# A change to a kernel

A Trainium2 kernel in Tile. Each change is traced through the code before it is run; then its result is given, and at the end why.

## The inputs

From the reference program:

~~~python
D_MODEL = 1024
BATCH = 1
SEQ = 512
DEPTH = 2
HEAD_DIM = 64
ATTN_HEADS = 8
ATTN_KV_HEADS = 2
ATTN_GROUP = ATTN_HEADS // ATTN_KV_HEADS
WINDOW = 128
ATTN_BLOCK = 128
ROPE_THETA = 10000.0
RET_HEADS = 4
RET_DK = 64
RET_DV = 64
RET_CHUNK = 128
GLA_HEADS = 4
GLA_DK = 32
GLA_DV = 64
GLA_CHUNK = 64
GLA_GATE_RANK = 16
GLA_GATE_NORMALIZER = 16.0
EPS = 1e-6
ATTN_W = ATTN_HEADS * HEAD_DIM
RET_W = RET_HEADS * RET_DV
GLA_W = GLA_HEADS * GLA_DV
D_MIX = ATTN_W + RET_W + GLA_W
IN_SIZES = (
    ATTN_HEADS * HEAD_DIM, ATTN_KV_HEADS * HEAD_DIM, ATTN_KV_HEADS * HEAD_DIM, ATTN_W,
    RET_HEADS * RET_DK, RET_HEADS * RET_DK, RET_HEADS * RET_DV, RET_W,
    GLA_HEADS * GLA_DK, GLA_HEADS * GLA_DK, GLA_HEADS * GLA_DV, GLA_W,
    GLA_GATE_RANK,
)
D_IN = sum(IN_SIZES)
IN_SPLITS = [int(s) for s in np.cumsum(IN_SIZES)[:-1]]
GRID_W = 64
CTX_LEN = 256
Q_BLOCK = 128
NEG_INF = -1e30
A_Q_HEADS = 8
A_KV_HEADS = 2
A_GROUP = A_Q_HEADS // A_KV_HEADS
B_HEADS = 8
def setup_inputs(seed=0):
    out = dict(first_inputs(seed))
    for name, value in second_inputs(seed + 1).items():
        if name != "x":
            out[name + "_2"] = value
    return out
def setup_inputs(seed=0):
    import zlib
    import numpy as np
    out = dict(_drawn_inputs(seed))
    spreads = {}
    factors = {'b_mod': 2.86,
     'pre_norm_gain': 3.553,
     'post_norm_gain': 6.371,
     'attn_sinks': 8.0,
     'gla_gate_b': 8.0,
     'gla_norm_gain': 8.0,
     'ev_sink_2': 8.0,
     'ev_q_norm_2': 6.237,
     'od_qk_norm_2': 8.0,
     'od_lambda_2': 8.0,
     'od_subln_2': 2.746}
    for name, (base, spread) in spreads.items():
        noise = np.random.default_rng([zlib.crc32(name.encode()), seed]).standard_normal(out[name].shape)
        drawn = base * np.exp(spread * noise) if base else spread * noise
        out[name] = __import__('jax').numpy.asarray(drawn.astype(out[name].dtype))
    for name, factor in factors.items():
        out[name] = (out[name] * factor).astype(out[name].dtype)
    return out
~~~

## The kernel

This version passes the check below. Parts that the changes do not touch are left out, as marked.

~~~python
import math
from contextlib import ExitStack
from functools import partial
import numpy as np
import concourse.bass as bass
import concourse.tile as tile
from concourse import mybir
from concourse._compat import with_exitstack
F32 = mybir.dt.float32
F32R = mybir.dt.float32r
I32 = mybir.dt.int32
U8 = mybir.dt.uint8
# ... lines 13 to 19 left out
S = 512
NT = S // 128
CL = 256
NCT = CL // 128
TK = S + CL
# ... lines 25 to 28 left out
O1 = dict(zip("aq ak av ag rq rk rv rg gq gk gv gg ga".split(),
# ... lines 30 to 35 left out
def heads(off, hs, rows, width=64):
    return np.concatenate([off + h * width + rows for h in hs])
def _block1_cols():
# ... lines 39 to 49 left out
    tm = [np.r_[o["gv"] + r(256), o["ga"] + r(16)], np.r_[o["rv"] + r(256), o["av"] + r(128)]]
# ... lines 51 to 67 left out
def _units(w, idx):
    k = w.shape[0] // 128
# ... lines 70 to 72 left out
def _modw(w):
    k, c = w.shape
# ... lines 75 to 77 left out
def _xt(x):
    return x.reshape(x.shape[-2], KD, 128).transpose(2, 1, 0)
# ... lines 80 to 88 left out
def _consts():
# ... lines 90 to 114 left out
    blk = np.zeros((128, 2), np.float32)
    blk[:64, 0] = 1
    blk[64:, 1] = 1
# ... lines 118 to 120 left out
    c["blk"] = np.c_[blk, blk4, np.ones((128, 1))].astype(np.float32)
# ... lines 122 to 129 left out
    ph = np.repeat([math.pi / 2, 0.0], 64).astype(np.float32)
    c["freq"] = np.c_[f, ph].astype(np.float32)
# ... lines 132 to 147 left out
class Net:
# ... lines 149 to 153 left out
        self.ps = p("psum", space=PSUM)
# ... lines 155 to 163 left out
    def tl(self, pool, shape, dt, tag, bufs):
        return pool.tile(shape, dt, tag=tag, bufs=bufs, name=self.name(tag))
    def pg(self, shape, dt=F32):
        return self.tl(self.sb, shape, dt, "pg", 10)
    def rp(self, shape, dt=F32):
        return self.tl(self.sb, shape, dt, "rp", 9)
    def sm(self, shape, dt=F32):
        return self.tl(self.sb, shape, dt, "sm", 24)
    def area(self, pool, name, **bufs):
        return lambda kind, shape, dt=F32: self.tl(pool, shape, dt, name + kind, bufs[kind])
    def bank(self, shape, tag="b"):
        return self.tl(self.ps, shape, F32, tag, 2)
# ... lines 176 to 181 left out
    def new_h(self, T, pool=None):
        if T == S:
            return tuple(self.tl(self.sb, [128, KD, T], F32R, t, 1) for t in ("hh", "hl"))
        t = self.tl(self.sb if pool is None else pool, [128, 2, KD, T], F32R, "hh" if pool is None else "hc", 1)
        return t[:, 0], t[:, 1]
    def const(self, name, shape, dt=F32, src=None):
        t = self.cp.tile(shape, dt, tag=name, name=name)
        self.nc.sync.dma_start(t, self.I[name] if src is None else src)
        return t
    def const_r(self, t, shape, name):
        r = self.cp.tile(shape, F32R, tag=name, name=name)
        self.nc.vector.tensor_copy(r, t)
        return r
    def scr(self, shape, name):
        return self.dr.tile(shape, F32, tag=name, name=name)
    def weave(self, *streams, until=False):
        live = [[g, n, 0] for g, n in streams]
        first, result = live[0], None
        while live:
            s = min(live, key=lambda s: s[2] / s[1])
            try:
                next(s[0])
                s[2] += 1
            except StopIteration as e:
                live.remove(s)
                if s is first:
                    result = e.value
                    if until:
                        break
            self.tick()
        return result
# ... lines 213 to 218 left out
    def tick(self):
        if self.bg is None:
            return
        self.due += self.rate
        while self.due >= 1 and self.bg is not None:
            self.due -= 1
            if next(self.bg, self) is self:
                self.bg = None
    def drain(self):
        if self.bg is not None:
# ... lines 229 to 233 left out
    def mm(self, out, lhsT, rhs, start, stop):
        self.nc.tensor.matmul(out, lhsT, rhs, start=start, stop=stop)
    def mms(self, out, pairs):
        for i, (a, b) in enumerate(pairs):
            self.mm(out, a, b, i == 0, i == len(pairs) - 1)
    def lo(self, out, src, hi, scale=1.0, eng="pool"):
        if scale == 1.0 and eng == "pool":
            self.nc.gpsimd.tensor_sub(out, src, hi)
        else:
            self.nc.vector.scalar_tensor_tensor(out, src, scale, hi, op0=ALU.mult, op1=ALU.subtract)
    def split(self, src, hi, lo, scale=1.0, eng="pool"):
        if scale == 1.0:
            self.nc.scalar.copy(hi, src)
# ... lines 247 to 251 left out
    def weights(self, src, n):
# ... lines 253 to 257 left out
        nc.scalar.copy(hi[:, :n], raw[:, :n])
# ... lines 259 to 262 left out
    def dense(self, src, h, T, ks=range(KD), tag="d"):
        hi, lo = self.weights(src, len(ks) * 128)
        ps = self.bank([128, T], tag)
        pairs = []
        for i, k in enumerate(ks):
            w = slice(i * 128, i * 128 + 128)
            pairs += [(hi[:, w], h[0][:, k, :]), (hi[:, w], h[1][:, k, :])]
        for i, k in enumerate(ks):
# ... lines 271 to 273 left out
    def dense_tok(self, src, h, T, n, per):
# ... lines 275 to 277 left out
        for k0 in range(0, KD, per):
            m = min(per, KD - k0)
            hi, lo = self.weights(src[:, k0:k0 + m, :].rearrange("p k c -> p (k c)"), m * n)
            for t in range(nt):
                tok = slice(t * 128, t * 128 + 128)
                for i in range(m):
                    w = slice(i * n, i * n + n)
                    k = k0 + i
                    self.mm(views[t], h[0][:, k, tok], hi[:, w], k == 0, False)
                    self.mm(views[t], h[1][:, k, tok], hi[:, w], False, False)
                    self.mm(views[t], h[0][:, k, tok], lo[:, w], False, k == KD - 1)
        return views
    def three(self, ps, w, hs):
        pairs = []
        for (wh, wl), (hh, hl) in zip(w, hs):
# ... lines 293 to 310 stand in the diff
        nc.gpsimd.tensor_tensor(r, ms, self.mhalf[:, None, :].to_broadcast([128, nt, n]), op=ALU.pow)
        return r
    def spread(self, cols, T, reps=None):
        nt = T // 128
        ps = self.bank([128, T])
        if reps is None:
            src = lambda t: cols[:, t, :].to_broadcast([128, 128])
        else:
            n = 128 // reps
            rep = self.rp([128, nt, n, reps])
            self.nc.vector.tensor_copy(rep, cols[:, :, :, None].to_broadcast([128, nt, n, reps]))
            src = lambda t: rep[:, t].rearrange("p a b -> p (a b)")
        for t in range(nt):
            self.nc.tensor.transpose(ps[:, t * 128:t * 128 + 128], src(t), self.ident)
        return ps
    def square(self, x, T):
        sq = self.rp([128, T])
        self.nc.scalar.activation(sq, x, AF.Square)
        return sq
    def square_sums(self, xs, T):
        out = []
        for i, x in enumerate(xs):
# ... lines 333 to 338 left out
    def rstd(self, sq, T, width=D):
        r = self.spread(self.rstd_cols(sq, T, None, width), T)
        o = self.rp([128, T])
        self.nc.scalar.copy(o, r)
# ... lines 343 to 351 left out
    def prenorm_steps(self, x, T, gain, shift, pool=None):
        nc = self.nc
        n = x.shape[1]
        r = self.rstd(self.square_sums([x[:, k, :] for k in range(n)], T), T)
        h = self.new_h(T, pool)
        for k in range(n):
            t = self.rp([128, T])
            nc.vector.scalar_tensor_tensor(t, x[:, k, :], gain[:, k:k + 1], r, op0=ALU.mult, op1=ALU.mult)
            if k % 2:
                nc.scalar.activation(h[0][:, k, :], t, AF.Identity, bias=shift[:, k:k + 1])
                nc.vector.scalar_tensor_tensor(h[1][:, k, :], t, shift[:, k:k + 1], h[0][:, k, :],
                                               op0=ALU.add, op1=ALU.subtract)
# ... lines 364 to 378 left out
    def boundary(self, y, ysq, xsrc, gain, nxt, xdst):
        nc = self.nc
        with self.phase("x") as ph:
            x = ph.tile([128, KD, S], F32, name=self.name("x"))
# ... lines 383 to 385 left out
            if y is not None:
                yield from self.postnorm_steps(x, y, ysq, S, gain)
            if xdst is not None:
# ... lines 389 to 391 left out
            if nxt is not None:
                return (yield from self.prenorm_steps(x, S, *nxt))
    def proj(self, f, ps, y, sq, T, first=True, last=True):
        nc = self.nc
        dst = y[f // 4][:, f % 4, :]
        if first:
            nc.scalar.copy(dst, ps)
        else:
            nc.vector.tensor_add(dst, ps, dst)
        if not last:
            return None
        if sq is None:
            return self.square(dst, T)
        t = self.square(dst, T)
        nc.gpsimd.tensor_add(sq, sq, t)
        return sq
    def silu_vec(self, src, name):
        nc = self.nc
        v = self.const(name, [128, KD], src=src)
        t = self.sm([128, KD])
        nc.scalar.activation(t, v, AF.Tanh, scale=0.5)
        nc.vector.scalar_tensor_tensor(t, t, 1.0, v, op0=ALU.add, op1=ALU.mult)
        nc.vector.tensor_scalar(v, t, 0.5, None, op0=ALU.mult)
        return v
    def mods_new(self, bias, groups, vecs, name):
        cp = self.common
        outs = [cp.tile([128, n * KD], F32, tag=f"{name}{i}", name=f"{name}{i}") for i, (_, n) in enumerate(vecs)]
        b = cp.tile([128, groups * KD], F32, tag=name + "b", name=name + "b")
        self.nc.sync.dma_start(b, bias)
        return outs, b, vecs
    def mods(self, m, wsrc, groups):
        nc = self.nc
        outs, b, vecs = m
        for g in groups:
            use = [i for i, (_, n) in enumerate(vecs) if g < n]
            for half in range(2):
                acc = {i: self.tl(self.sb, [128, 512], F32, "wm", 2) for i in use}
                for k in range(KD):
# ... lines 430 to 432 left out
                    for i in use:
# ... lines 434 to 436 left out
                        else:
                            nc.vector.scalar_tensor_tensor(acc[i], raw, v, acc[i], op0=ALU.mult, op1=ALU.add)
                for i in use:
                    ps = self.bank([128, 4])
                    for f in range(4):
                        self.mm(ps[:, f:f + 1], acc[i][:, f * 128:f * 128 + 128], self.ones_col, True, True)
                    w = slice(g * KD + half * 4, g * KD + half * 4 + 4)
                    nc.vector.tensor_add(outs[i][:, w], ps, b[:, w])
    def gain1(self, gain, scale, name):
        t = self.common.tile([128, KD], F32, tag=name, name=name)
        self.nc.vector.scalar_tensor_tensor(t, scale, 1.0, gain, op0=ALU.add, op1=ALU.mult)
# ... lines 448 to 452 left out
    def rope(self, f1, f2, tab, T, scale=1.0):
        nc = self.nc
        out = []
        if tab is None:
# ... lines 457 to 477 left out
    def rope_both(self, x, tab, T):
        nc = self.nc
        hi, m = self.rp([128, T], F32R), self.rp([128, T])
        if tab is None:
# ... lines 482 to 492 left out
    def put(self, dst, src):
        self.nc.sync.dma_start(dst, src if src.dtype == F32 else src.bitcast(F32))
    def get(self, dst, src):
        self.nc.sync.dma_start(dst.bitcast(F32), src)
    def q_put(self, scr, pieces, h0, n=4, r=32):
        for xi, parts in enumerate(pieces):
            for hl, t in enumerate(parts):
                o = hl * 2 * r + xi * r
                self.put(scr[o:o + r, h0:h0 + n, :].rearrange("r h t -> h r t"), t)
    def k_put(self, scr, pieces, h0, c0, T, n=4):
        for xi, parts in enumerate(pieces):
            for hl, t in enumerate(parts):
                dst = scr[hl, xi * 32:xi * 32 + 32, h0:h0 + n, c0:c0 + T]
                self.put(dst.rearrange("r h t -> h r t"), t)
    def k_put_both(self, scr, parts, c0, T):
        for hl, t in enumerate(parts):
            for xi in range(2):
                dst = scr[hl, xi * 32:xi * 32 + 32, 0:2, c0:c0 + T]
                self.put(dst.rearrange("r h t -> h r t"), t[xi * 64:xi * 64 + 64])
    def k_get(self, at, scr, h, c0, T):
        out = []
        for hl in range(2):
            t = at("k", [128, T], F32R)
            for d in range(2):
                self.get(t[d * 64:d * 64 + 64], scr[hl, :, h, c0:c0 + T])
            out.append(t)
        return out
    def q_get(self, at, scr, h, T):
        t = at("q", [128, T], F32R)
        self.get(t, scr[:, h, :])
        return t
    def vsplit(self, ps, heads):
        t = self.tl(self.vp, [128, heads, 2, 64], F32R, f"v{heads}", 4)
# ... lines 526 to 532 stand in the diff
        nm = self.sm([128, n])
        sums = self.sm([128, n, 2])
        if packed:
            nc.vector.reduce_max(nm, sp, axis=AX.X, negate=True)
            if sink is not None:
                nc.vector.scalar_tensor_tensor(nm, sink, -1.0, nm, op0=ALU.mult, op1=ALU.min)
        P = []
        for m in range(n):
            s = sp[:, m, :] if packed else sp[m]()
            c = nm[:, m:m + 1]
            if not packed:
                nc.vector.reduce_max(c, s, axis=AX.X, negate=True)
                if sink is not None:
                    nc.vector.scalar_tensor_tensor(c, sink[:, m:m + 1], -1.0, c, op0=ALU.mult, op1=ALU.min)
            p = at("p", [128, s.shape[-1]])
            nc.scalar.activation(p, s, AF.Exp, bias=c, accum_out=sums[:, m, 0:1])
            P.append(p)
        r = self.sm([128, n])
        if sink is not None:
            nc.vector.tensor_add(nm, nm, sink)
            nc.scalar.activation(sums[:, :, 1], nm, AF.Exp)
            nc.vector.tensor_add(r, sums[:, :, 0], sums[:, :, 1])
# ... lines 555 to 564 stand in the diff
        o = self.bank([128, n], "d")
        for kt, key in kts:
            pt = self.bank([128, n])
            for m in range(len(P)):
                nc.tensor.transpose(pt[:, m * 128:m * 128 + 128], P[m][:, kt * 128:kt * 128 + 128], self.ident)
            hl = self.pg([128, n], F32R), self.pg([128, n], F32R)
            self.split_ps(pt, *hl)
            vs = vpairs(key)
# ... lines 573 to 590 stand in the diff
        nc.scalar.activation(t, ps, AF.Tanh, scale=0.5)
        nc.vector.scalar_tensor_tensor(t, t, 1.0, ps, op0=ALU.add, op1=ALU.mult)
        return t
    def headnorm(self, o, gain=None):
        nc = self.nc
        cols = self.rstd_cols([self.square(x, S) for x in o], S, self.blk[:, 0:2], 64)
        for i, x in enumerate(o):
            r = self.spread(cols[:, :, 2 * i:2 * i + 2], S, 64)
            if gain is None:
# ... lines 600 to 602 left out
    def split_o(self, o, T, pool=None):
# ... lines 604 to 607 left out
    def out_proj(self, wsrc, h, T, out=None):
        y, sq = self.oy(T), None
# ... lines 610 to 614 left out
    def result(self, g):
        return self.weave((g, 1))
    def angles(self):
        nc, I = self.nc, self.I
        new = lambda dt=F32: self.pg([128, S], dt)
        pi_ = new(I32)
        nc.sync.dma_start(pi_, I["positions"].to_broadcast([128, S]))
# ... lines 622 to 627 left out
        for unit, bits, parts in ((two_pi * 4096, 7, 5), (two_pi, 8, 4)):
# ... lines 629 to 632 left out
            for i in range(parts):
# ... lines 634 to 636 left out
                nc.vector.scalar_tensor_tensor(a, k, -c, a, op0=ALU.mult, op1=ALU.add)
        nc.vector.tensor_scalar(a, a, fr[:, 1:2], None, op0=ALU.add)
# ... lines 639 to 647 left out
    def load_angles(self, tab):
        out = []
        for i, t in enumerate(tab):
# ... lines 651 to 662 left out
    def gla(self, q, k, gv, ga, l, o, ph):
        nc = self.nc
        gw, gb = self.gw[l], self.gb[l]
        lg = self.bank([128, NT, 128])
        for t in range(NT):
            self.mm(lg[:, t, :], ga[:, t * 128:t * 128 + 128], gw, True, False)
            self.mm(lg[:, t, :], self.ones_row, gb, False, True)
        e = self.pg([128, NT, 128])
# ... lines 671 to 673 left out
        nc.vector.scalar_tensor_tensor(e, lg, 0.0, e, op0=ALU.min, op1=ALU.subtract)
        la = [self.tl(ph, [128, NT, 128], F32R, f"la{i}", 1) for i in range(2)]
        self.split(e, *la, 1.0 / 16.0)
        acc = self.tl(self.sb, [128, 4, S], F32, "oy", 2)
        A = [acc[:, t, :].rearrange("p (h i) -> p h i", h=4) for t in range(NT)]
        for t in range(NT):
            nc.gpsimd.memset(A[t], 0.0)
        HT = 2
        qblk = [[self.tl(ph, [128, HT, 4, 128], F32R, f"qb{i}{j}", 1) for i in range(2)] for j in range(2)]
# ... lines 683 to 686 left out
        tot = self.sm([128, 2])
        fx = self.tl(ph, [128, 2, 128], F32, "fx", 1)
        def factors(p):
            f = self.tl(ph, [128, NT, 3, 128], F32, "f", 2)
# ... lines 691 to 705 left out
        def level(zk, zq):
            kh, kl = self.pg([128, N2], F32R), self.pg([128, N2], F32R)
            self.split(zk, kh, kl)
            qb = qblk[count[0] % 2]
            count[0] += 1
            for h in range(4):
# ... lines 712 to 714 left out
                else:
                    nc.scalar.copy(qb[0][r, :, h, :], v4(zq[r]))
                self.lo(qb[1][r, :, h, :], v4(zq[r]), qb[0][r, :, h, :], eng="dve" if h % 2 else "pool")
            return kh, kl, qb
        def pair(lv, jk, jq):
            kh, kl, qb = lv
# ... lines 721 to 723 left out
            self.mms(fl(ps), [(kh[:, c], fl(qb[0][:, jq])), (kh[:, c], fl(qb[1][:, jq])), (kl[:, c], fl(qb[0][:, jq]))])
            return ps
        def prod(parts):
            z = self.pg([128, N2])
# ... lines 728 to 733 left out
        for lvl in (7, 0, 1, 2, 3, 4, 5, 6):
            if lvl < 7 and lvl % 3 == 0:
                f = factors(lvl // 3)
            m = self.gla_mask[:, lvl, None, :].to_broadcast([128, 4, 128])
            for t0 in range(0, NT, HT):
# ... lines 739 to 755 left out
        for jt in range(NT):
            for i0 in range(jt - jt % 2, NT, 2):
                its = range(max(i0, jt), i0 + 2)
                n = len(its) * 128
                hl = [self.tl(ph, [128, 4, n], F32R, "A", 2) for _ in range(2)]
                for x, it in enumerate(its):
# ... lines 762 to 768 left out
                for h in range(4):
                    v = gv[jt][:, h].rearrange("p a d -> p (a d)")
                    for i in range(2):
                        self.mm(acc[h // 2][:, h % 2, q0:q0 + n], v, hl[i][:, h, :],
                                jt == 0 and i0 == 0 and i == 0, jt == NT - 1 and i == 1)
                yield
        for h in range(4):
            self.halves(acc[h // 2][:, h % 2, :], [(o[h // 2][64 * (h % 2):64 * (h % 2) + 64], lambda a: a)], S)
    def retention(self, at, qscr, kscr, rv, o):
        nc = self.nc
        for h in range(4):
            q, k = self.q_get(at, qscr, h, S), self.k_get(at, kscr, h, 0, S)
# ... lines 781 to 783 left out
            for jt in range(NT):
# ... lines 785 to 788 left out
                p = self.pg([128, n])
                nc.vector.tensor_tensor(p, ps, dec[:, :n], op=ALU.mult)
                hi, lo = self.pg([128, n], F32R), self.pg([128, n], F32R)
                self.split(p, hi, lo)
                w = rv[jt][:, h].rearrange("p a d -> p (a d)")
                self.mm(acc[:, jt * 128:], w, hi, jt == 0, False)
                self.mm(acc[:, jt * 128:], w, lo, False, jt == NT - 1)
            self.halves(acc, [(o[h // 2][64 * (h % 2):64 * (h % 2) + 64], lambda a: a)], S)
            yield
    def window1(self, at, qscr, kscr, av, sink, o):
        for g in range(2):
            kh, kl = self.k_get(at, kscr, g, 0, S)
            q = [self.q_get(at, qscr, 4 * g + m, S) for m in range(4)]
            for b in range(NT):
                sp = self.wide().rearrange("p a (c n) -> p (a c) n", c=2)
                k0 = max(b - 1, 0) * 128
                kc = slice(k0, k0 + 256)
                for m in range(4):
                    qq = q[m][:, b * 128:b * 128 + 128]
# ... lines 808 to 817 stand in the diff
        fm = lambda i, tag="d": self.dense(I["w_in"][l, i].rearrange("p k c -> p (k c)"), h, S, tag=tag)
        ob = self.tl(self.sb, [128, 4, S], F32, "oy", 2)
        og, orr = [ob[:, 2], ob[:, 3]], [ob[:, 0], ob[:, 1]]
        rq, rk = self.scr([128, 4, S], f"rq{l}"), self.scr([2, 64, 4, S], f"rk{l}")
        aq, ak = self.scr([128, 8, S], f"aq{l}"), self.scr([2, 64, 2, S], f"ak{l}")
        gates = self.scr([128, KD, S], f"gate{l}")
        rv, av = [], []
        def project():
            tab = self.load_angles(self.rtab)
            self.q_put(rq, self.rope(partial(fm, 2), partial(fm, 3), tab, S), 0)
            yield
            self.k_put(rk, self.rope(partial(fm, 4), partial(fm, 5), tab, S), 0, 0, S)
# ... lines 830 to 833 left out
            for g in range(2):
                self.q_put(aq, self.rope(partial(fm, 7 + 2 * g), partial(fm, 8 + 2 * g), tab, S, 0.125), 4 * g)
# ... lines 836 to 843 left out
        with self.phase("gla") as ph:
            q, k = (self.tl(ph, [128, S], F32, "q", 2) for _ in range(2))
            nc.scalar.activation(q, fm(0), AF.Copy, scale=32 ** -0.5)
            nc.scalar.copy(k, fm(1))
            gv, ga = [], []
            for v in self.dense_tok(I["w_tok_a"][l], h, S, 272, 3):
                gv.append(self.vsplit(v[:, 0:256], 4))
                t = self.sm([128, 16])
                nc.scalar.copy(t, v[:, 256:272])
                ga.append(t)
            gt = self.bank([16, S])
            for t in range(NT):
                nc.tensor.transpose(gt[:, t * 128:t * 128 + 128], ga[t], self.ident)
            gaT = self.pg([16, S])
            nc.scalar.copy(gaT, gt)
            self.weave((self.gla(q, k, gv, gaT, l, og, ph), 22), (project(), 14))
        self.headnorm(og, self.gla_gain[:, l:l + 1])
        oa = self.tl(self.sb, [128, 4, S], F32, "oy", 2)
        with self.phase("mix") as ph:
            ra = self.area(ph, "r", k=4, q=4)
            wa = self.area(ph, "w", k=3, q=7, p=12)
            self.weave((self.retention(ra, rq, rk, rv, orr), 4),
# ... lines 866 to 868 left out
        with self.phase("gate") as ph:
            for k in (6, 7, 4, 5, 0, 1, 2, 3):
                g = self.tl(ph, [128, S], F32, "g", 4)
# ... lines 872 to 876 left out
    def setup(self):
# ... lines 878 to 880 left out
        self.blk = self.const("blk", [128, 7])
        self.ones_col = self.blk[:, 6:7]
# ... lines 883 to 892 left out
    def setup1(self):
# ... lines 894 to 896 left out
        for p in range(2):
            t = self.pg([128, 4, 128])
# ... lines 899 to 901 left out
        for p in range(3):
            t = self.pg([128, 3, 128])
            nc.sync.dma_start(t, I["gla_w"][:, 3 * p:3 * p + 3])
            nc.vector.tensor_copy(self.gla_w[:, 3 * p:3 * p + 3], t)
        t = self.pg([128, 2, 256])
        nc.sync.dma_start(t, I["amask"])
        self.amask = self.const_r(t, [128, 2, 256], "amask_r")
        self.sink1 = self.const("sink1", [128, 16], src=I["attn_sinks"].to_broadcast([128, 16]))
# ... lines 910 to 920 left out
    def setup2(self):
        nc, I = self.nc, self.I
        self.cp = self.common
        t = self.pg([128, 384])
        nc.sync.dma_start(t, I["bmask"])
        self.bmask = self.const_r(t, [128, 384], "bmask_r")
        self.sink2 = self.const("sink2", [128, 8], src=I["ev_sink"].to_broadcast([128, 8]))
# ... lines 928 to 932 left out
        lp = self.pg([128, 4, 64])
        nc.sync.dma_start(lp, I["od_lambda"].to_broadcast([128, 256]))
        pr = self.pg([128, 2, 64])
        nc.vector.tensor_tensor(pr, lp[:, 0::2, :], lp[:, 1::2, :], op=ALU.mult)
        sm = self.sm([128, 2])
        nc.vector.reduce_sum(sm, pr, axis=AX.X)
        nc.scalar.activation(sm, sm, AF.Exp)
        self.lam = self.cp.tile([128, 1], F32, name="lam")
        nc.vector.tensor_sub(self.lam, sm[:, 0:1], sm[:, 1:2])
        nc.vector.tensor_scalar(self.lam, self.lam, LAM_INIT, None, op0=ALU.add)
        self.eka = self.scr([2, 64, 2, TK], "eka")
        self.ekn = self.scr([2, 64, 8, TK], "ekn")
        self.ekp = self.scr([2, 32, TK], "ekp")
        self.evb = self.scr([128, TK // 128, 8, 128], "evb")
        self.okc = self.scr([2, 64, 2, TK], "okc")
        self.okd = self.scr([2, 64, 8, TK], "okd")
        self.ovc = self.scr([128, TK // 128, 2, 128], "ovc")
        self.ovd = self.scr([128, TK // 128, 2, 4, 128], "ovd")
    def vtrans(self, ps, T):
        nc = self.nc
        v = self.rp([128, T])
        nc.scalar.copy(v, ps)
# ... lines 955 to 964 left out
    def latent(self, fs, T, gains):
        nc = self.nc
        xs = []
        for f in fs:
            x = self.rp([128, T])
            nc.scalar.copy(x, f())
# ... lines 971 to 973 left out
        for i, (x, g) in enumerate(zip(xs, gains)):
# ... lines 975 to 979 left out
    def even_project(self, h, T, c0, rope):
# ... lines 981 to 984 left out
        sc = dict(q=self.scr([128, 8, T], "eq" + tag), qn=self.scr([128, 8, T], "eqn" + tag),
                  qp=self.scr([64, 8, T], "eqp" + tag))
        va = []
        def window():
# ... lines 989 to 991 left out
            for g in range(2):
                self.q_put(sc["q"], self.rope(partial(fm, 1 + 2 * g), partial(fm, 2 + 2 * g), tab, T, 0.125), 4 * g)
# ... lines 994 to 996 left out
        def latent():
            (ck,) = self.latent([partial(fm, 6)], T, [self.mla_gain[:, 2:3]])
            hi, lo = self.weights(I["ev_w_ukv"], 1024)
            for i in range(4):
# ... lines 1001 to 1004 left out
                for hl, p in enumerate(parts):
# ... lines 1006 to 1029 left out
            for hl, p in enumerate((hi, lo)):
                self.put(self.ekp[hl, :, c0:c0 + T], p)
            yield
            cq = self.latent([partial(fm, 7), partial(fm, 8)], T, [self.mla_gain[:, 0:1], self.mla_gain[:, 1:2]])
# ... lines 1034 to 1040 left out
            for i in range(4):
                parts = self.rp([128, T], F32R), self.rp([128, T])
                self.split_ps(up(*w, i), *parts, sb)
                for hl, p in enumerate(parts):
                    self.put(sc["qn"][hl * 64:hl * 64 + 64, 2 * i:2 * i + 2, :].rearrange("r h t -> h r t"), p)
            yield
            w = self.weights(src[:, 1024:], 512)
            self.q_put(sc["qp"], self.rope(partial(up, *w, 0), partial(up, *w, 1), tab, T, sb), 0, 8, 16)
            yield
        return sc, va, window, latent
    def even_window(self, at, qs, va, vac, o):
        for g in range(2):
            kh, kl = self.k_get(at, self.eka, g, 0, TK)
            q = [self.q_get(at, qs, 4 * g + m, S) for m in range(4)]
            for b in range(NT):
                t0, t1 = max(b - 1, 0), min(b + 1, NT - 1)
                n = (t1 - t0 + 1) * 128
                loc = slice(CL + t0 * 128, CL + t0 * 128 + n)
                mask = self.bmask[:, 128 if b == 0 else 0:][:, :n]
                def score(m):
                    w = self.wide()
                    qq = q[m][:, b * 128:b * 128 + 128]
                    self.mms(w[:, 0, 512 - n:], [(qq, kh[:, loc]), (qq, kl[:, loc]), (self.ident_r, mask)])
# ... lines 1064 to 1073 stand in the diff
            kh, kl = self.k_get(at, self.eka, g, 0, CL)
            q = [self.q_get(at, qs, 4 * g + m, CL) for m in range(4)]
            for b in range(NCT):
                sp = self.wide().rearrange("p a (c n) -> p (a c) n", c=2)
                for m in range(4):
# ... lines 1079 to 1088 stand in the diff
        for c in range(0, K, 512):
            e = min(c + 512, K)
            self.mms(w[:, c // 512, :e - c], [(q, k[:, c:e]) for q, k in pairs])
        return w.rearrange("p a c -> p (a c)")[:, :K]
    def even_latent(self, at, sc, T, K, o):
        nt = T // 128
        kp = at("kp", [128, K], F32R)
        for i in range(4):
            self.get(kp[32 * i:32 * i + 32], self.ekp[i // 2, :, :K])
        for hd in range(8):
            kh, kl = self.k_get(at, self.ekn, hd, 0, K)
            qn = self.q_get(at, sc["qn"], hd, T)
            qp = at("q", [128, T], F32R)
            for d in range(2):
                self.get(qp[d * 64:d * 64 + 64], sc["qp"][:, hd, :])
            v = at("v", [128, K // 128, 128], F32R)
            self.get(v, self.evb[:, :K // 128, hd, :])
            def score(t):
                tok = slice(t * 128, t * 128 + 128)
# ... lines 1108 to 1116 stand in the diff
        xs, sq = [], []
        for f in fs:
            x = self.rp([128, T])
# ... lines 1120 to 1127 stand in the diff
    def qknorm_both(self, ps, T, gain):
        nc = self.nc
        nt = T // 128
        x = self.rp([128, T])
        nc.scalar.copy(x, ps)
        cols = self.rstd_cols([self.square(x, T)], T, self.blkk, 64)
        rep = self.rp([128, nt, 2, 2, 32])
        for i in range(2):
            nc.vector.tensor_copy(rep[:, :, i], cols[:, :, :, None].to_broadcast([128, nt, 2, 32]))
# ... lines 1137 to 1141 left out
    def odd_project(self, h, T, c0, rope):
# ... lines 1143 to 1147 left out
        sc = dict(c=self.scr([128, 8, T], "oqc"), d=self.scr([128, 8, T], "oqd")) if rope else None
        def diff(i):
            self.k_put(self.okd, self.rope(partial(fm, 1 + 2 * i), partial(fm, 2 + 2 * i), tab, T), 4 * i, c0, T)
            yield
            if rope:
                self.q_put(sc["d"], self.rope(partial(fm, 5 + 2 * i), partial(fm, 6 + 2 * i), tab, T, 0.125), 4 * i)
                yield
            for t, v in enumerate(self.dense_tok(I["od_w_tok"][i], h, T, 320, 3)):
                hl = self.rp([128, 2, 2, 128], F32R)
                src = v[:, 0:256].rearrange("p (h d) -> p h d", h=2)
                self.split_ps(src, hl[:, 0], hl[:, 1])
                self.put(self.ovd[:, c0 // 128 + t, :, 2 * i:2 * i + 2, :].rearrange("p a h d -> p a (h d)"),
                         hl.rearrange("p a h d -> p a (h d)"))
                vc = self.rp([128, 2, 64], F32R)
                self.split_ps(v[:, 256:320], vc[:, 0], vc[:, 1])
                self.put(self.ovc[:, c0 // 128 + t, i, :], vc.rearrange("p a d -> p (a d)"))
            yield
        def gqa():
            self.k_put_both(self.okc, self.rope_both(self.qknorm_both(fm(0), T, g[:, 4:5]), tab, T), c0, T)
            yield
            if rope:
                for i in range(2):
                    n = self.qknorm([partial(fm, 9 + 2 * i), partial(fm, 10 + 2 * i)], T, [g[:, 0:1], g[:, 1:2]])
# ... lines 1171 to 1190 stand in the diff
            k = [self.k_get(at, self.okd, 2 * h + j, 0, TK) for j in range(2)]
            q = [self.q_get(at, qs, 2 * h + j, S) for j in range(2)]
            v = [at("v", [128, TK // 128, 128], F32R) for _ in range(2)]
# ... lines 1194 to 1212 stand in the diff
    def ffn(self, l, h, T, hid_new):
        nc, I = self.nc, self.I
        wi, wo = I["ffn_w_in"], I["ffn_w_out"]
        y, sq = self.oy(T), None
        for gi, (j0, n) in enumerate(HGROUPS):
            hid = hid_new()
            for j in range(n):
                g = self.silu2(self.dense(wi[l, j0 + j].rearrange("p k c -> p (k c)"), h, T, tag="d"), T)
                pu = self.dense(wi[l, NFH + j0 + j].rearrange("p k c -> p (k c)"), h, T, tag="b")
# ... lines 1222 to 1229 left out
    def mods2(self, l, m, mc):
# ... lines 1231 to 1239 left out
        return pack(m, 6, "x"), pack(mc, mc.shape[1] // KD, "y")
    def run(self):
# ... lines 1242 to 1260 left out
        with self.phase("c2") as self.c2:
# ... lines 1262 to 1265 left out
            with self.phase("evp") as self.vp:
                with self.phase("ctx") as ph:
                    y, sq = self.result(self.out_proj(I["w_out"][1], h, S))
                    hc = self.prenorm(xc, CL, *mc[0], pool=ph)
                    scc, vac, winc, latc = self.even_project(hc, CL, 0, False)
                    h = self.weave((self.boundary(y, sq, x1, self.post_mod1(1), m[0], x2), 18),
                                   (self.chain(winc(), latc()), 8))
                oc = self.oy(CL)
                sc, va, win, lat = self.even_project(h, S, CL, True)
                with self.phase("ctxa") as ph:
                    at = self.area(ph, "c", kp=1, k=4, q=8, v=2, p=8)
                    self.weave((self.chain(self.even_ctx_window(at, scc["q"], vac, oc[0]),
                                           self.even_latent(at, scc, CL, CL, oc[1])), 20),
# ... lines 1279 to 1285 stand in the diff
                    yc, sqc = yield from self.out_proj(I["ev_w_out"], self.split_o(oc, CL, cf), CL)
                    self.postnorm(xc, yc, sqc, CL, mc[1])
                    hc = self.prenorm(xc, CL, *mc[2], pool=cf)
                    yield
                    def hid():
                        t = self.tl(cf, [128, 2, KD, CL], F32R, "hid", 1)
                        return t[:, 0], t[:, 1]
                    yc, sqc = yield from self.ffn(0, hc, CL, hid)
                    self.postnorm(xc, yc, sqc, CL, mc[3])
                rest = context()
                with self.phase("lat") as ph:
                    at = self.area(ph, "e", kp=1, k=2, q=2, v=1, p=4)
                    self.weave((self.even_latent(at, sc, S, TK, o[1]), 16), (rest, 45), until=True)
                y, sq = self.result(self.out_proj(I["ev_w_out"], self.split_o(o, S), S))
                h = self.weave((self.boundary(y, sq, x2, m[1], m[2], x3), 18), (rest, 12))
            self.background(self.mods(ada[1], I["ada_w"][1], (1, 0, 2, 4, 3, 5)), 2.2)
            with self.phase("ffn") as ph:
                hid = lambda: [self.tl(ph, [128, KD, S], F32R, "hid", 2) for _ in range(2)]
                y, sq = self.result(self.ffn(0, h, S, hid))
            self.drain()
            g2 = m[3]
            m, mc = self.mods2(1, *ada[1][0])
            with self.phase("ctx") as self.vp:
                hc = self.prenorm(xc, CL, *mc[0], pool=self.vp)
                _, diff, gqa = self.odd_project(hc, CL, 0, False)
                h = self.weave((self.boundary(y, sq, x3, g2, m[0], x4), 18),
                               (self.chain(diff(0), diff(1), gqa()), 8))
        with self.phase("odd") as ph:
# ... lines 1314 to 1324 stand in the diff
            hid = lambda: [self.tl(ph, [128, KD, S], F32R, "hid", 2) for _ in range(2)]
            y, sq = self.result(self.ffn(1, h, S, hid))
        self.result(self.boundary(y, sq, x1, m[3], None, self.out))
def _layout(a):
    f1, (ta, tb) = _block1_cols()
    sq = np.arange(D).reshape(KD, 128)
    fo, to = _odd_cols()
    uq = [np.concatenate([96 * h + np.arange(64) for h in (2 * i, 2 * i + 1)]) for i in range(4)]
# ... lines 1333 to 1373 left out
def kernel(**inputs):
# ... lines 1375 to 1378 left out
    I = {k: nc.dram_tensor(f"in_{k}", v.shape, mybir.dt.from_np(v.dtype), kind="ExternalInput").ap()
# ... lines 1380 to 1386 left out
~~~

## The check

Each version is built for the chip and then run in the instruction-level simulator with its race detector on. The run must end, and the outputs must be finite and agree with the reference within bounds. A version can fail by a data race, a semaphore race, a deadlock, NaN or inf, wrong values, a read of memory that it has not written, or a refusal by the build. The simulator fills memory that was never written with NaN and refuses most reads of bytes that still belong to an earlier tile. Tile gives a tile its slot at its first write; tiles of one tag take their slots in the order in which the code first writes them, while other ready work may be reordered; a deadlock over slots is found when the kernel is built.

## Change 1, to the kernel above

~~~diff
--- before.py
+++ after.py
@@ -293,18 +293,17 @@
             pairs += [(wh, hh), (wh, hl), (wl, hh)]
         self.mms(ps, pairs)
         return ps
-    def rstd_cols(self, sq_tiles, T, groups, width):
+    def rstd_cols(self, sq_tiles, T, groups, width, add=False):
         nc = self.nc
         nt = T // 128
-        per = 1 if groups is None else groups.shape[-1]
-        n = per * (len(sq_tiles) if groups is not None else 1)
+        groups, add = (self.ones_col, True) if groups is None else (groups, add)
+        per, m = groups.shape[-1], len(sq_tiles)
+        n = per if add else per * m
         ps = self.bank([128, nt, n])
-        rhs = self.ones_col if groups is None else groups
         for t in range(nt):
             for i, sq in enumerate(sq_tiles):
-                o = ps[:, t, :] if groups is None else ps[:, t, i * per:(i + 1) * per]
-                first, last = (i == 0, i == len(sq_tiles) - 1) if groups is None else (True, True)
-                self.mm(o, sq[:, t * 128:t * 128 + 128], rhs, first, last)
+                o = ps[:, t, :] if add else ps[:, t, i * per:(i + 1) * per]
+                self.mm(o, sq[:, t * 128:t * 128 + 128], groups, i == 0 or not add, i == m - 1 or not add)
         ms = self.sm([128, nt, n])
         nc.vector.tensor_scalar(ms, ps, 1.0 / width, EPS, op0=ALU.mult, op1=ALU.add)
         r = self.sm([128, nt, n])
@@ -526,7 +525,7 @@
         src = ps.rearrange("p (h d) -> p h d", d=64)
         self.split_ps(src, t[:, :, 0, :], t[:, :, 1, :])
         return t
-    def softmax(self, at, sp, sink=None):
+    def softmax(self, at, sp, sink=None, want_sums=False):
         nc = self.nc
         packed = not isinstance(sp, list)
         n = sp.shape[1] if packed else len(sp)
@@ -555,10 +554,7 @@
             nc.vector.reciprocal(r, r)
         else:
             nc.vector.reciprocal(r, sums[:, :, 0])
-        return P, r
-    def norm_p(self, P, r):
-        for m, p in enumerate(P):
-            self.nc.gpsimd.tensor_tensor(p, p, r[:, m:m + 1].to_broadcast(p.shape), op=ALU.mult)
+        return (P, r, sums) if want_sums else (P, r)
     def pv(self, P, kts, vpairs):
         nc = self.nc
         n = len(P) * 128
@@ -573,18 +569,25 @@
             for i, (v, part) in enumerate(vs):
                 self.mm(o, v, hl[part], kt == kts[0][0] and i == 0, kt == kts[-1][0] and i == len(vs) - 1)
         return o
-    def halves(self, ps, dst, T):
+    def halves(self, ps, dst, T, r=None):
         nc = self.nc
         t = self.pg([64, T])
         nc.scalar.copy(t, ps[64:128])
+        if r is None:
+            for d, sel in dst:
+                nc.vector.tensor_add(d, sel(ps[0:64]), sel(t))
+            return
+        rs = self.pg([64, T])
+        nc.scalar.copy(rs, self.spread(r[:, :, None], T)[0:64])
+        nc.vector.tensor_add(t, ps[0:64], t)
         for d, sel in dst:
-            nc.vector.tensor_add(d, sel(ps[0:64]), sel(t))
-    def heads_out(self, ps, o, g, b):
+            nc.gpsimd.tensor_tensor(d, sel(t), sel(rs), op=ALU.mult)
+    def heads_out(self, ps, o, g, b, r):
         dst = []
         for par in range(2):
             d = o[64 * par:64 * par + 64, 2 * g:2 * g + 2, b * 128:b * 128 + 128]
             dst.append((d, lambda a, par=par: a.rearrange("p (m q) -> p m q", m=4)[:, par::2, :]))
-        self.halves(ps, dst, 512)
+        self.halves(ps, dst, 512, r)
     def silu2(self, ps, T):
         nc = self.nc
         t = self.rp([128, T])
@@ -808,10 +811,9 @@
                     self.mms(sp[:, m, :], [(qq, kh[:, kc]), (qq, kl[:, kc]),
                                            (self.ident_r, self.amask[:, min(b, 1), :])])
                 P, r = self.softmax(at, sp, sink[:, 4 * g:4 * g + 4])
-                self.norm_p(P, r)
                 kts = [(0, 0)] if b == 0 else [(0, b - 1), (1, b)]
                 ps = self.pv(P, kts, lambda t: [(av[t][:, g].rearrange("p a d -> p (a d)"), i) for i in range(2)])
-                self.heads_out(ps, o, g, b)
+                self.heads_out(ps, o, g, b, r)
                 yield
     def layer1(self, l, h):
         nc, I = self.nc, self.I
@@ -1064,10 +1066,9 @@
                     self.mms(w[:, 1, :CL], [(qq, kh[:, :CL]), (qq, kl[:, :CL])])
                     return w.rearrange("p a c -> p (a c)")[:, 512 - n:512 + CL]
                 P, r = self.softmax(at, [partial(score, m) for m in range(4)], self.sink2[:, 4 * g:4 * g + 4])
-                self.norm_p(P, r)
                 kts = [(i, va[t0 + i]) for i in range(n // 128)] + [(n // 128 + i, vac[i]) for i in range(NCT)]
                 ps = self.pv(P, kts, lambda v: [(v[:, g].rearrange("p a d -> p (a d)"), i) for i in range(2)])
-                self.heads_out(ps, o, g, b)
+                self.heads_out(ps, o, g, b, r)
                 yield
     def even_ctx_window(self, at, qs, vac, o):
         for g in range(2):
@@ -1079,10 +1080,9 @@
                     qq = q[m][:, b * 128:b * 128 + 128]
                     self.mms(sp[:, m, :], [(qq, kh), (qq, kl)])
                 P, r = self.softmax(at, sp, self.sink2[:, 4 * g:4 * g + 4])
-                self.norm_p(P, r)
                 ps = self.pv(P, [(i, vac[i]) for i in range(NCT)],
                              lambda v: [(v[:, g].rearrange("p a d -> p (a d)"), i) for i in range(2)])
-                self.heads_out(ps, o, g, b)
+                self.heads_out(ps, o, g, b, r)
                 yield
     def scores(self, pairs, K):
         w = self.wide()
@@ -1108,9 +1108,8 @@
                 return self.scores([(qn[:, tok], kh), (qn[:, tok], kl), (qp[:, tok], kp)], K)
             P, r = self.softmax(at, [partial(score, t) for t in range(nt)])
             yield
-            self.norm_p(P, r)
             ps = self.pv(P, [(i, i) for i in range(K // 128)], lambda i: [(v[:, i, :], a) for a in range(2)])
-            self.halves(ps, [(o[64 * (hd % 2):64 * (hd % 2) + 64, hd // 2, :], lambda a: a)], T)
+            self.halves(ps, [(o[64 * (hd % 2):64 * (hd % 2) + 64, hd // 2, :], lambda a: a)], T, r)
             yield
     def qknorm(self, fs, T, gains):
         nc = self.nc
@@ -1120,8 +1119,7 @@
             nc.scalar.copy(x, f())
             xs.append(x)
             sq.append(self.square(x, T))
-        nc.gpsimd.tensor_add(sq[0], sq[0], sq[1])
-        r = self.spread(self.rstd_cols([sq[0]], T, self.blk[:, 2:6], 64), T, 32)
+        r = self.spread(self.rstd_cols(sq, T, self.blk[:, 2:6], 64, True), T, 32)
         for x, g in zip(xs, gains):
             nc.vector.scalar_tensor_tensor(x, x, g, r, op0=ALU.mult, op1=ALU.mult)
         return xs
@@ -1171,20 +1169,18 @@
                     self.q_put(sc["c"], self.rope(lambda: n[0], lambda: n[1], tab, T, 0.125), 4 * i)
                     yield
         return sc, diff, gqa
-    def odd_gqa(self, at, qs, o):
-        for g in range(2):
-            kh, kl = self.k_get(at, self.okc, g, 0, TK)
-            v = at("v", [128, TK // 128, 128], F32R)
-            self.get(v, self.ovc[:, :, g, :])
-            q = [self.q_get(at, qs, 4 * g + m, S) for m in range(4)]
-            for b in range(NT):
-                score = lambda m: self.scores([(q[m][:, b * 128:b * 128 + 128], k) for k in (kh, kl)], TK)
-                P, r = self.softmax(at, [partial(score, m) for m in range(4)])
-                self.norm_p(P, r)
-                ps = self.pv(P, [(i, i) for i in range(TK // 128)],
-                             lambda i: [(v[:, i, :], a) for a in range(2)])
-                self.heads_out(ps, o, g, b)
-                yield
+    def odd_gqa(self, at, qs, o, g):
+        kh, kl = self.k_get(at, self.okc, g, 0, TK)
+        v = at("v", [128, TK // 128, 128], F32R)
+        self.get(v, self.ovc[:, :, g, :])
+        q = [self.q_get(at, qs, 4 * g + m, S) for m in range(4)]
+        for b in range(NT):
+            score = lambda m: self.scores([(q[m][:, b * 128:b * 128 + 128], k) for k in (kh, kl)], TK)
+            P, r = self.softmax(at, [partial(score, m) for m in range(4)])
+            ps = self.pv(P, [(i, i) for i in range(TK // 128)],
+                         lambda i: [(v[:, i, :], a) for a in range(2)])
+            self.heads_out(ps, o, g, b, r)
+            yield
     def odd_diff(self, at, qs, o, heads):
         nc = self.nc
         for h in heads:
@@ -1194,19 +1190,23 @@
             for a in range(2):
                 self.get(v[a], self.ovd[:, :, a, h, :])
             A = []
+            rn = self.sm([128, NT])
             for t in range(NT):
                 tok = slice(t * 128, t * 128 + 128)
                 score = lambda j: self.scores([(q[j][:, tok], kk) for kk in k[j]], TK)
-                P, r = self.softmax(at, [partial(score, j) for j in range(2)])
-                nc.vector.tensor_tensor(r[:, 1:2], r[:, 1:2], self.lam, op=ALU.mult)
-                self.norm_p([P[1]], r[:, 1:2])
-                nc.vector.scalar_tensor_tensor(P[0], P[0], r[:, 0:1], P[1], op0=ALU.mult, op1=ALU.subtract)
+                P, r, sums = self.softmax(at, [partial(score, j) for j in range(2)], want_sums=True)
+                nc.vector.tensor_scalar(rn[:, t:t + 1], r[:, 0:1], -1.0, None, op0=ALU.mult)
+                c = self.sm([128, 1])
+                nc.vector.tensor_scalar(c, sums[:, 0, 0:1], r[:, 1:2], self.lam, op0=ALU.mult, op1=ALU.mult)
+                nc.vector.scalar_tensor_tensor(P[0], P[1], c, P[0], op0=ALU.mult, op1=ALU.subtract)
                 A.append(P[0])
                 yield
             ps = self.pv(A, [(i, i) for i in range(TK // 128)],
                          lambda i: [(v[0][:, i, :], 0), (v[0][:, i, :], 1), (v[1][:, i, :], 0)])
             x = self.pg([128, S])
-            nc.scalar.copy(x, ps)
+            rs = self.pg([128, S])
+            nc.scalar.copy(rs, self.spread(rn[:, :, None], S))
+            nc.vector.tensor_tensor(x, ps, rs, op=ALU.mult)
             r = self.rstd([self.square(x, S)], S, 128)
             nc.vector.scalar_tensor_tensor(o[:, h, :], x, self.subln, r, op0=ALU.mult, op1=ALU.mult)
             yield
@@ -1279,7 +1279,7 @@
                                (win(), 4))
                 o = self.oy(S)
                 with self.phase("win") as ph:
-                    at = self.area(ph, "e", k=2, q=6, p=6)
+                    at = self.area(ph, "e", k=2, q=5, p=8)
                     self.weave((self.even_window(at, sc["q"], va, vac, o[0]), 8), (lat(), 7))
             with self.phase("cf") as cf:
                 def context():
@@ -1314,11 +1314,12 @@
             self.vp = ph
             o = self.oy(S)
             sc, diff, gqa = self.odd_project(h, S, CL, True)
-            at = self.area(ph, "o", k=4, q=5, v=2, p=8)
+            da = self.area(ph, "d", k=4, q=2, v=2, p=5)
+            ga = self.area(ph, "g", k=2, q=4, v=1, p=6)
             self.steps(diff(0))
-            self.weave((self.odd_diff(at, sc["d"], o[1], (0, 1)), 10), (diff(1), 3))
-            self.weave((self.odd_diff(at, sc["d"], o[1], (2, 3)), 10), (gqa(), 3))
-            self.weave((self.odd_gqa(at, sc["c"], o[0]), 8))
+            self.weave((self.odd_diff(da, sc["d"], o[1], (0, 1)), 10), (gqa(), 3))
+            self.weave((self.odd_gqa(ga, sc["c"], o[0], 0), 4), (diff(1), 3))
+            self.weave((self.odd_diff(da, sc["d"], o[1], (2, 3)), 10), (self.odd_gqa(ga, sc["c"], o[0], 1), 4))
         y, sq = self.result(self.out_proj(I["od_w_out"], self.split_o(o, S), S))
         h = self.result(self.boundary(y, sq, x4, m[1], m[2], x1))
         with self.phase("ffn") as ph:
~~~

### Trace

1. The hunks in order.
   - `rstd_cols`: new `add` flag. It touches one "b" bank, two `sm` tiles and the start/stop flags.
   - `softmax` can also return `sums`, and `norm_p` is gone.
   - `halves`/`heads_out` take `r`: a second `pg` tile, one more "b" bank through `spread`, and a multiply on GpSimd.
   - `window1`, `even_window`, `even_ctx_window` and `even_latent` pass `r` on.
   - `qknorm` sums two squares in PSUM.
   - `odd_gqa` handles one `g` per call.
   - `odd_diff` defers normalisation: tiles `rn`, `c`, `rs`.
   - `win` area: q 6→5, p 6→8.
   - The odd phase gets two areas, `da` and `ga`, and a new weave order.

2. `rstd_cols`. With `groups is None`, `groups` is `self.ones_col` [128,1], and `add` is True, so n=1 and flags run `i == 0` to `i == m - 1`, as before. In `headnorm`, per=2, m=2, n=4, and each matmul starts and stops alone. In `qknorm`, per=4, m=2, n=4: at t=0 columns 0:4 receive sq[0] with start, then sq[1] adding; t=1 uses columns 4:8. Does the start at t=1 spoil t=0? The Trainium skill's PSUM page says a start clears written-bits over the bank, not data. Group t=0 is finished by then, so its sums stay. The result [128,nt,4] matches `spread(..., 32)`: 4 groups of 32 rows.

3. `spread(r[:, :, None], T)`. For heads, `r` is [128,4] and T=512, so nt=4; `cols[:, t, :]` is [128,1], broadcast to [128,128] and transposed, giving ps[p, t*128+q] = r[q,t]. `pv` places head m at columns m*128, so column m*128+q is scaled by r[q,m]. For `even_latent`, n=nt (4 for S, 2 for CL), and column blocks are token tiles. Both line up.

4. Operands in `halves`. `rs` is filled on ScalarE from PSUM rows 0:64. `tensor_add(t, ps[0:64], t)` has one PSUM input on VectorE, the permitted number. The GpSimd multiply reads `t` and `rs`, both SBUF, so the no-PSUM rule holds. For par=1 it writes `o` at partitions 64:128 from inputs at 0:64. Is that shift legal on GpSimd? Both inputs start at 0, and start partitions are quadrant multiples. The Trainium skill describes cores working on their own slices and warns that consecutive Pool instructions are no barrier between cores; no printed rule forbids the shift. `t` and `rs` come from other engines, and Tile orders those edges. This is a residual risk.

5. Banks. `pv` keeps `o` in tag "d" while `pt` and then `spread` rotate through two "b" banks. The first `pt` is read by the split before reuse, and nothing holds a "b" bank across a yield here. In `odd_diff`, `ps` is in "d", the spread in "b", and `rstd` takes "b" later. This closes.

6. `odd_diff` algebra. The intended value is P0/s0 − lam·P1/s1. `c` = s0·(1/s1)·lam. The vector op makes P1·c − P0, and `rn` = −1/s0 scales it after `pv`: P0/s0 − lam·P1/s1. Without a sink `sums[:, :, 1]` is never written, but the code reads only `sums[:, 0, 0:1]`, written by `accum_out`. Each s lies between about 1 and 768, so nothing overflows. The two pointer scalars are both fp32.

7. Can `rn` exhaust the 24 `sm` slots? It is written at t=0 and last read after t=3. Later own tiles: `c` at t=0, then nm, sums, r, c for three trips: 13. In the third weave (10 against 4), progress goes diff 1, gqa 1, diff 2–3, gqa 2, diff 4–6, gqa 3, diff 7–8, gqa 4. Two gqa steps of 3 tiles fall in each window: 19 in all. In the first weave `gqa()` adds at most two steps of 2: 17. Both stay below 24.

8. `da` p=5. At t=0: P0 and P1, with P1 done after the subtraction. At t=3, A holds three tiles plus P0 and P1: exactly 5. Strict rotation would differ: the sixth tile, P1 at t=2, would come back to A[0]'s slot and stall. Which is it? The Tile description allocates from a free pool, so P1 of earlier trips supplies slots. The passing `prenorm_steps` points the same way: `r` stays live over eight `t` tiles of the 9-slot "rp" tag while other streams take "rp" tiles. At the next head, the transposes in `pv` have released A. Five suffice.

9. Other counts. `da` k=4, q=2, v=2 cover one head. `ga` k=2, q=4, v=1 cover one `g`; p=6 serves four P tiles per step, the next step waiting on the earlier `pv`. `win` needs four q of 5 and four p of 8. The extra `pg` tile in `halves` dies within its step.

10. Who writes before the new order reads? `diff(0)` fills okd heads 0–3, ovd heads 0–1 and ovc index 0; the first weave's `odd_diff` (0, 1) reads okd 0–3. `gqa()` finishes there, filling okc and `sc["c"]`. `odd_gqa` g=0 then reads ovc index 0, ready. `diff(1)`, in the second weave, fills okd 4–7, ovd heads 2–3 and ovc index 1, before `odd_diff` (2, 3) and g=1. The weave drains both streams because `until` is False. The c0=0 halves came from the "ctx" phase.

11. Space. The odd phase's area before: 12+10+6+24 = 52 KiB. After: `da` 12+4+6+15 = 37 and `ga` 6+8+3+18 = 35, so 72 KiB for the two areas. The total cannot be formed, as the fixed pools are left out. For comparison, the passing "lat" phase holds 28 KiB, plus "hc" 16 and "hid" 16 in `cf`, plus 4 of va tiles, 64 KiB, with the whole of `c2` (context data) open above it; the odd phase runs after `c2` closes. `win` grows by at most 5−2 = 3 KiB, to about 36, with `cf` not open. Room looks likely.

12. Dropped `norm_p`. `even_latent` still carries `r` across one yield as before, read a little later. Unnormalised P stays at or below 1 because the sink is in the maximum, and `r` includes it.

13. Weighing. No certain fault appears. The riskiest new access is `P[1]` at t=2 in five p slots, closed by free-pool slot choice; behind it stand the shifted GpSimd write and the odd-phase space. The forecast is a pass.

Verdict before the run: it passes the check (chance of passing: 77 in 100).

### Result

The version passed the check.

## Why change 1 passed

A near version produced NaN or inf:

~~~text
NonfiniteError: ovc_6779 has 65536 nan elements, 66.66666666666666%
~~~

From that version to this one:

~~~diff
--- before.py
+++ after.py
@@ -1170,17 +1170,16 @@
                     yield
         return sc, diff, gqa
-    def odd_gqa(self, at, qs, o):
-        for g in range(2):
-            kh, kl = self.k_get(at, self.okc, g, 0, TK)
-            v = at("v", [128, TK // 128, 128], F32R)
-            self.get(v, self.ovc[:, :, g, :])
-            q = [self.q_get(at, qs, 4 * g + m, S) for m in range(4)]
-            for b in range(NT):
-                score = lambda m: self.scores([(q[m][:, b * 128:b * 128 + 128], k) for k in (kh, kl)], TK)
-                P, r = self.softmax(at, [partial(score, m) for m in range(4)])
-                ps = self.pv(P, [(i, i) for i in range(TK // 128)],
-                             lambda i: [(v[:, i, :], a) for a in range(2)])
-                self.heads_out(ps, o, g, b, r)
-                yield
+    def odd_gqa(self, at, qs, o, g):
+        kh, kl = self.k_get(at, self.okc, g, 0, TK)
+        v = at("v", [128, TK // 128, 128], F32R)
+        self.get(v, self.ovc[:, :, g, :])
+        q = [self.q_get(at, qs, 4 * g + m, S) for m in range(4)]
+        for b in range(NT):
+            score = lambda m: self.scores([(q[m][:, b * 128:b * 128 + 128], k) for k in (kh, kl)], TK)
+            P, r = self.softmax(at, [partial(score, m) for m in range(4)])
+            ps = self.pv(P, [(i, i) for i in range(TK // 128)],
+                         lambda i: [(v[:, i, :], a) for a in range(2)])
+            self.heads_out(ps, o, g, b, r)
+            yield
     def odd_diff(self, at, qs, o, heads):
         nc = self.nc
@@ -1316,9 +1315,10 @@
             o = self.oy(S)
             sc, diff, gqa = self.odd_project(h, S, CL, True)
-            at = self.area(ph, "o", k=4, q=6, v=2, p=8)
+            da = self.area(ph, "d", k=4, q=2, v=2, p=5)
+            ga = self.area(ph, "g", k=2, q=4, v=1, p=6)
             self.steps(diff(0))
-            self.weave((self.odd_diff(at, sc["d"], o[1], (0, 1)), 10), (gqa(), 3))
-            self.weave((self.odd_gqa(at, sc["c"], o[0]), 8), (diff(1), 3))
-            self.weave((self.odd_diff(at, sc["d"], o[1], (2, 3)), 10))
+            self.weave((self.odd_diff(da, sc["d"], o[1], (0, 1)), 10), (gqa(), 3))
+            self.weave((self.odd_gqa(ga, sc["c"], o[0], 0), 4), (diff(1), 3))
+            self.weave((self.odd_diff(da, sc["d"], o[1], (2, 3)), 10), (self.odd_gqa(ga, sc["c"], o[0], 1), 4))
         y, sq = self.result(self.out_proj(I["od_w_out"], self.split_o(o, S), S))
         h = self.result(self.boundary(y, sq, x4, m[1], m[2], x1))
~~~

The easiest place to break is the order in which `odd_gqa` reads the scratch `ovc` that `odd_project` fills. `diff(i)` writes index i of it in its last part: `self.put(self.ovc[:, c0 // 128 + t, i, :], ...)`.

In the near version one `odd_gqa` covers both values of g and is woven as 8 against `diff(1)` as 3. By the weave arithmetic its fifth call, the first of g=1, is issued after only two steps of `diff(1)`. So `self.get(v, self.ovc[:, :, g, :])` reads index 1 before the third step has put it. That slice has 128·6·128 = 98304 elements. The "ctx" phase wrote token tiles 0 and 1, while tiles 2 to 5 were unwritten: 128·4·128 = 65536, the message's count and its 66.67%. Tile can order a read only after a write that the code has already traced. Here the write came later.

The change takes g as an argument. g=0 runs beside `diff(1)`, needing only index 0 from `diff(0)`. g=1 starts in the next `weave`, and since `until` is False the earlier `weave` has run `diff(1)` to its end. `odd_diff` for heads (2, 3) gets its okd and ovd data from the same completed stream. The rule comes from the code and the checker's NaN fill.

The trace in hindsight. The forecast was right. Step 10 decided it: it names the writer of ovc index 1 and the drained weave.

Step 11 is false in "plus 4 of va tiles, 64 KiB": the `evp` phase closes before `cf` opens, so the listed items are 28+16+16 = 60 KiB.

Step 12 is false in "because the sink is in the maximum": `even_latent`, `odd_gqa` and `odd_diff` pass no sink; the row maximum bounds P.

The recounted slot figures hold: 19 and 17 of 24 `sm`. The result settles that five `p` slots suffice and that space fits. Steps 7, 8 and 11 rested partly on left-out lines or free-slot behaviour. The shifted GpSimd write of step 4 on a chip: not run.

To carry over. When streams are rewoven, run the weave fractions by hand and check that each scratch slice a reader loads was put by a step issued earlier, index by index, above all where one generator covers several indices.
